# A change to a kernel

A Trainium2 kernel in raw Bass. Each change is traced through the code before it is run; then its result is given, and at the end why.

## The inputs

From the reference program:

~~~python
D_MODEL = 1024
BATCH = 1
SEQ = 512
DEPTH = 1
CHUNK = 64
N_META = 16
Q_BLOCK = 128
EPS = 1e-6
GLA_HEADS = 4
GLA_DK = 64
GLA_DV = 128
GLA_GATE_RANK = 16
GLA_TAU = 16.0
GLA_QK = GLA_HEADS * GLA_DK
GLA_VW = GLA_HEADS * GLA_DV
MLA_HEADS = 4
MLA_Q_RANK = 256
MLA_KV_RANK = 128
MLA_NOPE = 128
MLA_ROPE = 64
MLA_V = 128
MLA_OUT = MLA_HEADS * MLA_V
ROPE_BASE = 10000.0
D_MIX = GLA_VW + MLA_OUT
IN_WIDTHS = (GLA_QK, GLA_QK, GLA_VW, GLA_VW, GLA_GATE_RANK, MLA_Q_RANK, MLA_KV_RANK, MLA_ROPE)
D_IN = sum(IN_WIDTHS)
N_GROUPS = 8
EXPERTS_PER_GROUP = 8
N_EXPERTS = N_GROUPS * EXPERTS_PER_GROUP
TOP_K = 2
D_EXPERT = 512
MOE_BLOCK = 128
HG_HEADS = 8
HG_DK = 64
HG_DV = 64
HG_WIDTH = HG_HEADS * HG_DK
CONV_WIDTH = 512
CONV_K = 3
N_BRANCH = 2
PEER_HEADS = 8
PEER_NKEYS = 128
PEER_N = PEER_NKEYS * PEER_NKEYS
PEER_QDIM = 256
PEER_HALF = PEER_QDIM // 2
PEER_TOPK = 16
PEER_BLOCK = 128
IN_SPLITS = [HG_WIDTH] * 4 + [CONV_WIDTH] * 3 + [N_BRANCH * D_MODEL]
def setup_inputs(seed=0):
    out = dict(first_inputs(seed))
    for name, value in second_inputs(seed + 1).items():
        if name != "x":
            out[name + "_2"] = value
    return out
def setup_inputs(seed=0):
    import zlib
    import numpy as np
    out = dict(_drawn_inputs(seed))
    spreads = {}
    factors = {'mla_q_norm': 4.65,
     'mla_kv_norm': 3.791,
     'router_group_b': 11.61,
     'router_expert_b': 12.656,
     'hg_lb_logits_2': 4.142,
     'hg_out_norm_g_2': 12.171,
     'norm_final_g_2': 23.859,
     'gla_b_a': 3.236,
     'gla_out_norm': 6.238,
     'ffn_norm': 3.574,
     'norm_ffn_g_2': 10.805}
    for name, (base, spread) in spreads.items():
        noise = np.random.default_rng([zlib.crc32(name.encode()), seed]).standard_normal(out[name].shape)
        drawn = base * np.exp(spread * noise) if base else spread * noise
        out[name] = __import__('jax').numpy.asarray(drawn.astype(out[name].dtype))
    for name, factor in factors.items():
        out[name] = (out[name] * factor).astype(out[name].dtype)
    return out
~~~

## The kernel

This version passes the check below. Parts that the changes do not touch are left out, as marked.

~~~python
import math
from contextlib import ExitStack
import numpy as np
import concourse.bass as bass
from concourse import mybir
F32 = mybir.dt.float32
U32 = mybir.dt.uint32
I32 = mybir.dt.int32
ACT = mybir.ActivationFunctionType
ALU = mybir.AluOpType
AX = mybir.AxisListType
P = 128
D = 1024
KD = D // P
# ... lines 15 to 20 left out
MAIN = slice(META, L)
HT = SEQ // 2
FIRST, SECOND = slice(META, META + HT), slice(META + HT, L)
PIECES = (slice(0, META), MAIN)
HALVES = (slice(0, L // 2), slice(L // 2, L))
GLA_H, GLA_DK, GLA_DV, GLA_TAU, GATE_RANK = 4, 64, 128, 16.0, 16
MLA_H, NOPE, ROPE, MLA_V = 4, 128, 64, 128
N_GROUPS, PER_GROUP, D_EXPERT = 8, 8, 512
N_EXPERTS = N_GROUPS * PER_GROUP
KE = D_EXPERT // P
SLOTS = 64
SPILL = (2 * SEQ - 1) // SLOTS
MOE_RING = 9
# ... lines 34 to 39 left out
RING = 10
# ... lines 41 to 43 left out
def _vec(names):
    at = 0
    for name, width in names:
        VEC[name] = slice(at, at + width)
# ... lines 48 to 52 left out
class Chain:
    def __init__(self, engine, sem):
        self.engine, self.sem, self.n = engine, sem, 0
    def __call__(self, instruction):
        self.n += 1
        instruction.then_inc(self.sem, 1)
        self.engine.wait_ge(self.sem, self.n)
class Core:
# ... lines 61 to 64 left out
    def sem(self, name):
        self.sems.append(self.nc.alloc_semaphore(name=name))
        return self.sems[-1]
# ... lines 68 to 73 left out
    def sb(self, name, shape, dt=F32):
        return self.stack.enter_context(self.nc.sbuf_tensor("sb_" + name, shape, dt))
    def stage(self, name):
        return Stage(self, name)
class Stage:
# ... lines 79 to 85 left out
    def sb(self, name, shape, dt=F32):
        return self.stack.enter_context(self.core.nc.sbuf_tensor(f"{self.name}_{name}", shape, dt))
    def sem(self, name):
        return self.core.sem(f"{self.name}_{name}")
U = 4
class Weights:
    def __init__(self, core):
# ... lines 93 to 97 left out
        self.turns, self.loads = 0, 0
# ... lines 99 to 103 left out
def rows_ahead(core, sp, w):
    sp.dma_start(core.w.rows[:], w).then_inc(core.w.rows_ready, 16)
    core.w.loads += 1
# ... lines 107 to 115 left out
FIRST_JOBS = ("T11", "T0", "T1", "T2", "T3", "V4", "V0", "V1", "V2", "V3", "MU", "T10", "T8", "T9", "T4", "T5",
# ... lines 117 to 121 left out
def first_mixer(core, A, y):
    nc, ps, vec, ident = core.nc, core.psum, core.vec, core.ident
    PAIRS, NC, HALF = 2, SEQ // CHUNK, L // 2
    SCALE = float(NOPE + ROPE) ** -0.5
    with core.stage("mix1") as st:
# ... lines 127 to 150 left out
        h, h_in = core.h, [st.sem(f"h{n}") for n in range(KD // 2)]
        ones_set, vec_in, ident_in, n_squared, n_summed, n_inverse, n_root, xn_ready = (
            st.sem(n) for n in ("ones", "vec", "ident", "nsq", "nsum", "ninv", "nroot", "xn"))
        sq = [t1[:, 0, 0:SEQ], t1[:, 1, 0:SEQ], b[:, 0, 0:SEQ], b[:, 1, 0:SEQ]]
        mean = [kd[:, 0, 0:SEQ], kd[:, 1, 0:SEQ], eb[:, 0, 0:SEQ], eb[:, 1, 0:SEQ]]
        (loaded, acts, dves, act_out, dve_out, job_ps, gate_ps, logit, lsig, b_ready, e_ready, kd_ready, k_ready,
         kt_ps, kt_ready, u_ps, state_ready, s_ps, s_ready, o_ps, sq_ready, inv_ready, rs_ready, silu_ready,
         sqk_ready, sqq_ready, invk, invq, rsk, rsq, kvn_ready, qn_ready, y_ready, roped) = (st.sem(n) for n in (
# ... lines 159 to 161 left out
        p_ps, mx, ex, pn, t_ps, t_out, pv_ps, pv_out = (
            st.sem(n) for n in ("psc", "mx", "ex", "pn", "tp", "to", "pvp", "pvo"))
# ... lines 164 to 175 left out
        def free_for(pe, name):
            if at[name] >= 2:
                old = FIRST_JOBS[at[name] - 2]
                if old in BY_VECTOR:
                    pe.wait_ge(dve_out, BY_VECTOR.index(old) + 1)
                else:
                    pe.wait_ge(act_out, act_jobs.index(old) + 1)
# ... lines 183 to 208 left out
        with nc.Block() as block:
            @block.sync
            def _(sp):
# ... lines 212 to 228 left out
            def _(pe):
# ... lines 230 to 277 left out
                def updates():
                    pe.wait_ge(kt_ready, 1)
                    pe.wait_ge(act_out, act_jobs.index("V3") + 1)
                    for p in range(PAIRS):
                        for j in range(1, NC):
                            side = (j - 1) % 2
                            rows = slice(CHUNK * side, CHUNK * side + CHUNK)
# ... lines 285 to 297 left out
                def gla_scores(i):
# ... lines 299 to 303 left out
                    c = slice(META + P * i, META + P * (i + 1))
                    for hd in range(GLA_H):
                        r = slice(64 * (hd % 2), 64 * (hd % 2) + 64)
# ... lines 307 to 309 left out
                def gla_out(hd):
                    if hd == 0:
                        pe.wait_ge(s_ready, 2 * NT)
                    r = slice(64 * (hd % 2), 64 * (hd % 2) + 64)
# ... lines 314 to 368 left out
                def scores(n):
# ... lines 370 to 377 left out
                    r = slice(64 * (hd % 2), 64 * (hd % 2) + 64)
                    qc = slice(P * i, P * (i + 1))
                    for half, c in enumerate(HALVES if i == 3 else (slice(0, keys_of(n)),)):
# ... lines 381 to 409 left out
                pe.wait_ge(core.w.rows_ready, 16 * core.w.loads)
# ... lines 411 to 461 left out
            def _(pool):
                pool.memset(core.ones[:], 1.0).then_inc(ones_set, 1)
            @block.scalar
            def _(act):
# ... lines 466 to 564 left out
            def _(dve):
                step = Chain(dve, dves)
                for half, c in enumerate(HALVES):
                    dve.wait_ge(n_summed, half + 1)
                    step(dve.tensor_scalar(n_mean[:, c], ps[:, half, 0:HALF], 1.0 / D, EPS, ALU.mult, ALU.add))
# ... lines 570 to 694 left out
def route(core, A, y, wr, landed, gathered, T_rows, gates, block_tok, spill):
    nc, ps, ident, h = core.nc, core.psum, core.ident, core.h
# ... lines 697 to 699 left out
    W = 2 * NT
    with core.stage("route") as st:
        router, bias, tri = st.sb("wr", [P, KD, NR]), st.sb("bias", [P, NR]), st.sb("tri", [P, P])
# ... lines 703 to 716 left out
        slf, slots, su, sf = st.sb("slf", [P, W]), st.sb("slots", [P, W], U32), st.sb("su", [P, 2, W], U32), st.sb("sf", [P, 2, W])
# ... lines 718 to 735 left out
        (loaded, wr_ready, added, chunk_ps, logits_ps, logits_out, lg_ps, squared, folded, row_out, inv_ready,
         rs_ready, scaled, saved, own, a_in, a_out, pick_ready, count_ps, rank_ps, hot_ready, table_ps, cleared,
         table_ready) = (st.sem(n) for n in (
             "ld", "wr", "added", "chunk", "lgps", "lgout", "lg", "sq", "fold", "ro", "inv",
# ... lines 740 to 742 left out
        def tokens(i):
            return slice(META + i * P, META + (i + 1) * P)
        with nc.Block() as block:
            @block.sync
            def _(sp):
# ... lines 748 to 752 left out
                for n in range(MOE_RING - 1):
                    sp.dma_start(wr[n], expert_weights(A, n)).then_inc(landed[n], 16)
# ... lines 755 to 759 left out
                sp.dma_start(wr[last], expert_weights(A, last)).then_inc(landed[last], 16)
            @block.tensor
            def _(pe):
# ... lines 763 to 808 left out
            def _(act):
# ... lines 810 to 829 left out
            def _(dve):
# ... lines 831 to 846 left out
                step(dve.tensor_scalar(total[:], total[:], 1.0 / D, EPS, ALU.mult, ALU.add))
# ... lines 848 to 890 left out
                step(dve.tensor_scalar(first, io[:, 0:N_EXPERTS], float(SLOTS), None, ALU.mult))
                step(dve.tensor_scalar(spilt, first, -1.0, float((N_EXPERTS - 1) * SLOTS), ALU.mult, ALU.add))
# ... lines 893 to 895 left out
                step(dve.tensor_scalar(more[:], more[:], SLOTS.bit_length() - 1, None, ALU.logical_shift_right))
                step(dve.tensor_copy(nb, more[:]))
                step(dve.tensor_tensor_scan(nbe, core.ones[:, 0:N_EXPERTS], nb, 0.0, ALU.mult, ALU.add))
                step(dve.tensor_tensor(base, nbe, nb, ALU.subtract))
                step(dve.scalar_tensor_tensor(out=base, in0=base, scalar=float(SLOTS), in1=spilt, op0=ALU.mult, op1=ALU.add))
                dve.wait_ge(rank_ps, 1)
                ranks = ps[:, 6, 0:NT * N_EXPERTS].rearrange("p (i e) -> p i e", e=N_EXPERTS)
                step(dve.tensor_tensor(rank, ranks, first.unsqueeze(1).to_broadcast([P, NT, N_EXPERTS]), ALU.add))
                step(dve.scalar_tensor_tensor(out=over, in0=ranks, scalar=float(SLOTS),
                                              in1=base.unsqueeze(1).to_broadcast([P, NT, N_EXPERTS]), op0=ALU.is_ge, op1=ALU.mult))
                step(dve.tensor_tensor(rank, rank, over, ALU.add))
                step(dve.tensor_tensor(sl.rearrange("p j i e -> p j (i e)"), pick.rearrange("p j i e -> p j (i e)"),
                                       rank.rearrange("p i e -> p (i e)").unsqueeze(1).to_broadcast([P, 2, NT * N_EXPERTS]), ALU.mult))
                step(dve.tensor_reduce(slf[:].rearrange("p (j i) -> p j i", i=NT), sl, AX.X, ALU.add))
                step(dve.tensor_copy(slots[:], slf[:]))
                step(dve.tensor_scalar(su[:, 0], slots[:], P - 1, None, ALU.bitwise_and))
                step(dve.tensor_scalar(su[:, 1], slots[:], 7, None, ALU.logical_shift_right))
                step(dve.tensor_copy(sf[:], su[:]))
                step(dve.tensor_tensor(in_block, io[:, 0:NB].unsqueeze(1).to_broadcast([P, W, NB]),
                                       sf[:, 1].unsqueeze(2).to_broadcast([P, W, NB]), ALU.is_equal))
                step(dve.tensor_tensor(high, in_block.unsqueeze(3).to_broadcast([P, W, NB, 2]),
                                       tok[:].unsqueeze(2).to_broadcast([P, W, NB, 2]), ALU.mult))
                for part in range(2):
                    c = slice(part * W // 2, (part + 1) * W // 2)
                    step(dve.tensor_tensor(low[:, c], order[:].unsqueeze(1).to_broadcast([P, W // 2, P]),
                                           sf[:, 0, c].unsqueeze(2).to_broadcast([P, W // 2, P]), ALU.is_equal))
                    dve.sem_inc(hot_ready, 1)
                step(dve.tensor_copy(ex[:, NS:NS + 1], nbe[:, N_EXPERTS - 1:N_EXPERTS]))
                dve.wait_ge(table_ps, 1)
                step(dve.tensor_scalar(high[:, 0], ps[:, 0, 0:2 * NB].rearrange("p (b o) -> p b o", o=2), float(EMPTY), None, ALU.add))
                dve.tensor_copy(block_tok[:], high[:, 0]).then_inc(table_ready, 1)
                dve.wait_ge(a_out, 1)
                step(dve.tensor_reduce(gsum[:], gd[:], AX.X, ALU.add))
                step(dve.reciprocal(gp[:], gsum[:]))
                step(dve.tensor_scalar(eo[:], ea[:], 1.0, None, ALU.add))
                step(dve.reciprocal(er[:], eo[:]))
                step(dve.tensor_tensor(gates[:, 0], gp[:], er[:], ALU.mult))
                step(dve.tensor_tensor(gates[:, 1], gates[:, 0], ea[:], ALU.mult))
                step(dve.tensor_tensor(le, nbe.unsqueeze(1).to_broadcast([P, NS, N_EXPERTS]),
                                       io[:, 0:NS].unsqueeze(2).to_broadcast([P, NS, N_EXPERTS]), ALU.is_le))
                step(dve.tensor_reduce(ex[:, 0:NS], le, AX.X, ALU.add))
                step(dve.tensor_scalar(ex[:, 0:NS], ex[:, 0:NS], float(N_EXPERTS - 1), None, ALU.min))
                step(dve.tensor_copy(spill[:], ex[0:1, :]))
            @block.gpsimd
            def _(pool):
                for u in range(2):
                    pool.wait_ge(w_used[u], turns + 2)
                    pool.memset(xg[:, u], 0.0).then_inc(cleared, 1)
                pool.wait_ge(table_ready, 1)
                pool.wait_ge(saved, 16 * NT)
                for q in range(2):
                    pool.wait_ge(cleared, q + 1)
                    pool.indirect_dma_start(out=xg[:, q], out_offset=None, in_=T_rows,
                                            in_offset=bass.IndirectOffsetOnAxis(ap=block_tok[:, q, 0:1], axis=0),
                                            bounds_check=SEQ - 1, oob_is_err=False).then_inc(gathered[q], 16)
GATE, UP, DOWN = range(3)
def _weight_order():
    order = []
    for q in range(N_EXPERTS // 2):
        order += [(q, kind, half) for kind in (GATE, UP) for half in range(2)]
        if q >= 1:
            order += [(q - 1, DOWN, half) for half in range(2)]
    return order + [(N_EXPERTS // 2 - 1, DOWN, half) for half in range(2)]
WEIGHT_ORDER = _weight_order()
WEIGHT_AT = {load: n for n, load in enumerate(WEIGHT_ORDER)}
def expert_weights(A, n):
    q, kind, half = WEIGHT_ORDER[n]
    return expert_rows_of(A)[kind][2 * q + half]
def expert_rows_of(A):
    return (A["w_gate"].rearrange("e p k f -> e p (k f)"), A["w_up"].rearrange("e p k f -> e p (k f)"),
            A["w_down"].rearrange("e p k f -> e p (k f)"))
def experts(core, A, wr, landed, gathered, got, work, T_rows, Y_rows, block_tok, spill):
    nc, ps, ident = core.nc, core.psum, core.ident
    F, RING, PAIRS = D_EXPERT, MOE_RING, N_EXPERTS // 2
    S2 = 2 * SLOTS
    gain = core.vec[:, VEC["ffn_dims"]]
    source = expert_rows_of(A)
    uses = PAIRS * 6
    with core.stage("moe") as st:
        idx = st.sb("idx", [S2, 2], U32)
# ... lines 976 to 984 stand in the diff
                                         "gpool", "gpe"))
        def weights(slot, k, width, c0, n):
            return wr[slot][:, k * width + c0:k * width + c0 + n]
        def turn_tokens(pe, u, n, wait):
            pe.wait_ge(gathered[u], wait)
            pe.wait_ge(x_ready, n)
            pe.sem_inc(gate_pe, 1)
            for k in range(KD):
                last = nc.tensor.transpose(ps[:, k // 4, (k % 4) * S2:(k % 4 + 1) * S2], xg[:, u, k::KD], ident[:])
            last.then_inc(turned, 1)
        def into(pe, kind, bank, u, slots, waits):
            for half in range(2):
                pe.wait_ge(landed[slots[half]], waits[half])
            for k in range(KD):
                for half in range(2):
                    r = slice(SLOTS * half, SLOTS * half + SLOTS)
                    last = nc.tensor.matmul(ps[r, bank], xT[:, u, k, r], weights(slots[half], k, F, 0, F),
                                            start=k == 0, stop=k == KD - 1)
            last.then_inc(used[kind], 1)
        def turn_hidden(pe, n):
            pe.wait_ge(hd_ready, n + 1)
            pe.wait_ge(h_ready, n)
            pe.sem_inc(gate_pe, 1)
# ... lines 1008 to 1014 stand in the diff
            pe.wait_ge(yo_ready, 2 * n)
            for b in range(2):
# ... lines 1017 to 1023 stand in the diff
            act.wait_ge(used[UP], n + 1)
            act.wait_ge(hd_ready, n)
            act.activation(sg, ps[:, 2], ACT.Silu).then_inc(sg_ready, 1)
        def result_out(act, u, n, wait):
            act.wait_ge(used[DOWN], n + 1)
            act.wait_ge(stored[u], wait)
            for b in range(2):
                act.activation(yo[:, u, b * 512:(b + 1) * 512], ps[:, 6 + b], ACT.Copy).then_inc(yo_ready, 1)
        def tokens_out(dve, u, n, seen):
            dve.wait_ge(turned, n + 1)
            dve.wait_ge(used[UP], seen)
            dve.tensor_tensor(xT[:, u], ps[:, 0:2].rearrange("p b (k s) -> p (b k) s", s=S2),
                              gain.unsqueeze(2).to_broadcast([P, KD, S2]), ALU.mult).then_inc(x_ready, 1)
        def hidden(dve, n):
# ... lines 1038 to 1053 stand in the diff
                with engine.If(n_spill > b * 2):
                    body(b)
# ... lines 1056 to 1065 stand in the diff
                        e = sp.value_load(spill[0:1, slice_of(b * 2 + half)], min_val=0, max_val=N_EXPERTS - 1)
                        for kind in range(3):
                            sp.dma_start(wr[2 * kind + half], source[kind][e]).then_inc(landed[2 * kind + half], 16)
                spilled(sp, body)
                sp.wait_ge(all_stored, 1)
                placed = Y_rows.rearrange("(j i p) d -> i p j d", j=2, p=P)
                for i in range(NT):
                    sp.dma_start(expert_sums(wr, i), placed[i]).then_inc(got[i], 16)
            @block.gpsimd
            def _(pool):
                def take(q):
                    pool.indirect_dma_start(out=xg[:, q % 2], out_offset=None, in_=T_rows,
                                            in_offset=bass.IndirectOffsetOnAxis(ap=block_tok[:, q, 0:1], axis=0),
                                            bounds_check=SEQ - 1, oob_is_err=False).then_inc(gathered[q % 2], 16)
                for q in range(PAIRS):
                    if q + 2 < PAIRS:
                        pool.wait_ge(turned, q + 1)
                        take(q + 2)
                    pool.wait_ge(yo_ready, 2 * q + 2)
                    pool.indirect_dma_start(out=Y_rows, out_offset=bass.IndirectOffsetOnAxis(ap=block_tok[:, q, 1:2], axis=0),
                                            in_=yo[:, q % 2], in_offset=None,
                                            bounds_check=2 * SEQ - 1, oob_is_err=False).then_inc(stored[q % 2], 16)
                def body(b):
                    pool.wait_ge(turned, b + PAIRS)
                    pool.tensor_copy(idx[:], block_tok[:, slice_of(b + PAIRS)].rearrange("p b o -> p (b o)")).then_inc(idx_ready, 1)
                    pool.wait_ge(idx_ready, b + 1)
                    pool.sem_inc(gate_pool, 1)
                    pool.indirect_dma_start(out=xg[:, 0], out_offset=None, in_=T_rows,
                                            in_offset=bass.IndirectOffsetOnAxis(ap=idx[:, 0:1], axis=0),
                                            bounds_check=SEQ - 1, oob_is_err=False).then_inc(gathered[0], 16)
                    pool.wait_ge(yo_ready, b * 2 + (2 * PAIRS + 2))
                    pool.sem_inc(gate_pool, 1)
                    pool.indirect_dma_start(out=Y_rows, out_offset=bass.IndirectOffsetOnAxis(ap=idx[:, 1:2], axis=0),
                                            in_=yo[:, 0], in_offset=None,
                                            bounds_check=2 * SEQ - 1, oob_is_err=False).then_inc(stored[0], 16)
                    pool.wait_ge(stored[0], (b + PAIRS // 2 + 1) * 16)
                    pool.sem_inc(gate_pool, 1)
                spilled(pool, body)
                for u in range(2):
                    pool.wait_ge(stored[u], 16 * (PAIRS // 2))
                pool.sem_inc(all_stored, 1)
            @block.tensor
            def _(pe):
                turn_tokens(pe, 0, 0, 16)
                for q in range(PAIRS):
                    pe.wait_ge(x_ready, q + 1)
# ... lines 1112 to 1123 stand in the diff
                    pe.wait_ge(x_ready, b + PAIRS + 1)
                    pe.wait_ge(hd_ready, b + PAIRS)
# ... lines 1126 to 1132 stand in the diff
                tokens_out(dve, 0, 0, 0)
                for q in range(PAIRS):
# ... lines 1135 to 1151 stand in the diff
                spilled(act, body)
def slice_of(n):
    return bass.ds(n, 1)
def expert_sums(wr, i):
    return wr[i // 2][:, 2 * D * (i % 2):2 * D * (i % 2 + 1)].rearrange("p (j d) -> p j d", j=2)
def combine(core, A, wr, got, gates):
    nc, ps, ident, vec, h, xn = core.nc, core.psum, core.ident, core.vec, core.h, core.y
    HALF_TOKENS = SEQ // 2
    final, mix2 = vec[:, VEC["final"]], vec[:, VEC["mix2"]]
    with core.stage("comb") as st:
        g = [expert_sums(wr, i) for i in range(NT)]
        sq, spare = wr[2].rearrange("p (k c) -> p k c", c=SEQ), wr[3]
        gains = st.sb("gains", [P, 2, KD])
        square = spare[:, 0:KD * P].rearrange("p (k c) -> p k c", c=P)
        m3, m4, r4 = core.m3, spare[:, KD * P:KD * P + SEQ], spare[:, KD * P + SEQ:KD * P + 2 * SEQ]
        own = st.sem("own")
        (weighed, mixed, t_ps, added, squared, gains_ready, summed, plain, inv4, root4) = (
            st.sem(n) for n in ("weighed", "mixed", "tps", "added", "sq", "gains", "sum", "plain", "inv4", "root4"))
        def tile(x, i):
            return x[:, :, META + i * P:META + (i + 1) * P]
        def half(n):
            return slice(n * HALF_TOKENS, (n + 1) * HALF_TOKENS)
        with nc.Block() as block:
            @block.sync
            def _(sp):
                first_tiles(core, sp, second_weights(A))
                rows_ahead(core, sp, A["w_v2"])
            @block.tensor
            def _(pe):
                def total(n, side, weights, ready):
                    for k in range(KD):
                        last = nc.tensor.matmul(ps[:, 2 * n + side, 0:HALF_TOKENS], weights[k], sq[:, k, half(n)],
                                                start=k == 0, stop=k == KD - 1)
                    last.then_inc(ready, 1)
                for i in range(NT):
                    pe.wait_ge(mixed, i + 1)
                    for k in range(KD):
                        last = nc.tensor.transpose(ps[:, 2 * i + k // 4, (k % 4) * P:(k % 4 + 1) * P],
                                                   g[i][:, 0, k * P:(k + 1) * P], ident[:])
                    last.then_inc(t_ps, 1)
                pe.wait_ge(gains_ready, 1)
                pe.wait_ge(squared, 2)
                total(0, 1, [square[:, k] for k in range(KD)], summed)
                pe.wait_ge(squared, 4)
                total(1, 1, [square[:, k] for k in range(KD)], summed)
                for n in range(2):
                    total(n, 0, [core.ones[:]] * KD, plain)
            @block.scalar
            def _(act):
                def weigh(i):
                    act.wait_ge(got[i], 16)
                    act.activation(g[i][:, 1], g[i][:, 1], ACT.Copy, scale=gates[:, 1, i:i + 1]).then_inc(weighed, 1)
                for i in range(NT):
                    weigh(i)
                for i in range(NT):
                    act.wait_ge(added, i + 1)
                    act.activation(sq[:, :, i * P:(i + 1) * P], tile(h, i), ACT.Square).then_inc(squared, 1)
                for n in range(2):
                    act.wait_ge(inv4, n + 1)
                    act.activation(r4[:, half(n)], m4[:, half(n)], ACT.Sqrt).then_inc(root4, 1)
            @block.vector
            def _(dve):
                step = Chain(dve, own)
                step(dve.tensor_tensor(gains[:, 0], final, final, ALU.mult))
                step(dve.tensor_tensor(gains[:, 1], final, mix2, ALU.mult))
                for k in range(KD):
                    last = dve.tensor_scalar(square[:, k], core.ones[:], gains[:, 0, k:k + 1], EPS, ALU.mult, ALU.add)
                last.then_inc(gains_ready, 1)
                def add(i):
                    dve.wait_ge(t_ps, i + 1)
                    dve.tensor_tensor(tile(h, i), tile(h, i), ps[:, 2 * i:2 * i + 2].rearrange("p b (k c) -> p (b k) c", c=P),
                                      ALU.add).then_inc(added, 1)
                for i in range(NT):
                    dve.wait_ge(got[i], 16)
                    dve.wait_ge(weighed, i + 1)
                    dve.scalar_tensor_tensor(out=g[i][:, 0], in0=g[i][:, 0], scalar=gates[:, 0, i:i + 1],
                                             in1=g[i][:, 1], op0=ALU.mult, op1=ALU.add).then_inc(mixed, 1)
                    if i >= 1:
                        add(i - 1)
                add(NT - 1)
                dve.wait_ge(added, NT)
                def statistics(n):
                    c = half(n)
                    dve.wait_ge(summed, n + 1)
                    step(dve.tensor_scalar(m4[:, c], ps[:, 2 * n + 1, 0:HALF_TOKENS], 1.0 / D, EPS * EPS, ALU.mult, ALU.add))
                    step(dve.reciprocal(m4[:, c], m4[:, c]))
                    dve.sem_inc(inv4, 1)
                def mean(n):
                    c = half(n)
                    dve.wait_ge(plain, n + 1)
                    step(dve.tensor_scalar(m3[:, c], ps[:, 2 * n, 0:HALF_TOKENS], 1.0 / D, EPS, ALU.mult, ALU.add))
                def normalized(n):
                    c, hc = half(n), slice(META + n * HALF_TOKENS, META + (n + 1) * HALF_TOKENS)
# ... lines 1245 to 1255 left out
def first_block(core, A):
    nc = core.nc
    T_rows = nc.dram_tensor("token_rows", (SEQ, D), F32, kind="Internal").ap()
    Y_rows = nc.dram_tensor("expert_rows", (2 * SEQ, D), F32, kind="Internal").ap()
    with core.stage("ffn1") as st:
        y = core.y
        gates = st.sb("gates", [P, 2, NT])
        block_tok, spill = st.sb("block_tok", [2 * SLOTS, MOE_BLOCKS // 2, 2], U32), st.sb("spill", [1, SPILL + 2], U32)
        first_mixer(core, A, y)
        with core.stage("ffn1w") as s2:
            ring = s2.sb("w", [P, MOE_RING - 1, KD * D_EXPERT])
            wr = [ring[:, n] for n in range(MOE_RING - 1)] + [core.w.rows[:].rearrange("p k c -> p (k c)")]
            landed = [s2.sem(f"landed{n}") for n in range(MOE_RING)]
            got = [s2.sem(f"got{n}") for n in range(NT)]
            gathered = [s2.sem(f"gathered{u}") for u in range(2)]
            route(core, A, y, wr, landed, gathered, T_rows, gates, block_tok, spill)
            experts(core, A, wr, landed, gathered, got, y, T_rows, Y_rows, block_tok, spill)
            combine(core, A, wr, got, gates)
# ... lines 1274 to 1279 left out
def first_search(core):
# ... lines 1281 to 1283 left out
    weights = room[:, 2048:4096].rearrange("p (s k c) -> p s k c", s=2, k=KD)
    return keys, q, room[:, 1792:2048], weights
def second_mixer(core, A, ya1, halo):
    nc, ps, vec, ident = core.nc, core.psum, core.vec, core.ident
    NC, NL = SEQ // CHUNK, len(LEVELS) + 1
    with core.stage("mix2") as st:
# ... lines 1290 to 1302 left out
        F = st.sb("F", [P, 2, KH, SEQ])
        Q, K = st.sb("Q", [P, 2, KH, SEQ]), st.sb("K", [P, 2, KH, SEQ])
# ... lines 1305 to 1308 left out
        query_in, raw, query_ps = (st.sem(n) for n in ("qin", "raw", "qps"))
# ... lines 1310 to 1312 left out
        (loaded, dves, pools, lb_in, lb_out, sig, forget, logf, b_ready, e_ready, k_ready, q_act, v_ps, copied, g_act,
         kt_ps, kt_out, u_ps, state_ready, cleared, d_ready, f_ready, ql, kl, s_ps, s_out, o_ps, sq_ready, ss_ps,
         mean_out, inv_ready, rs_ready, silu_g, y_ready, conv_done, sig_a, sig_b, merged, added, next_sq, next_ss, next_inv,
         next_root) = (st.sem(n) for n in (
# ... lines 1317 to 1320 left out
        inv3, root3 = st.sem("inv3"), st.sem("root3")
# ... lines 1322 to 1328 left out
        with nc.Block() as block:
            @block.sync
            def _(sp):
# ... lines 1332 to 1344 left out
            def _(pe):
# ... lines 1346 to 1355 left out
                def values():
                    pe.wait_ge(core.w.rows_ready, 16 * core.w.loads)
# ... lines 1358 to 1369 left out
                def updates():
                    pe.wait_ge(kt_out, NT)
                    pe.wait_ge(copied, 2 * KH + NT)
                    for j in range(NC - 1):
                        i, r = j // 2, slice(CHUNK * (j % 2), CHUNK * (j % 2) + CHUNK)
                        for hd in range(HG_H):
                            c = slice(HG_D * hd, HG_D * hd + HG_D)
                            o = slice(HG_D * (hd % 2), HG_D * (hd % 2) + HG_D)
# ... lines 1378 to 1380 left out
                def level(n, tiles=range(NT)):
# ... lines 1382 to 1386 left out
                    for i in tiles:
# ... lines 1388 to 1390 left out
                        c = slice(P * i, P * (i + 1))
                        for hd in range(HG_H):
                            r = slice(64 * (hd % 2), 64 * (hd % 2) + 64)
# ... lines 1394 to 1398 left out
                def outputs():
                    pe.wait_ge(s_out, 2 * NL * NT)
                    for p in range(KH):
                        for i in range(NT):
                            for half in range(2):
                                r = slice(64 * half, 64 * half + 64)
                                c = slice((2 * p + half) * HG_D, (2 * p + half + 1) * HG_D)
# ... lines 1406 to 1494 left out
            def _(act):
# ... lines 1496 to 1570 left out
            def _(pool):
# ... lines 1572 to 1598 left out
            def _(dve):
# ... lines 1600 to 1709 left out
                step(dve.tensor_scalar(next_mean, ps[:, 6, 0:HT], 1.0 / D, EPS, ALU.mult, ALU.add))
# ... lines 1711 to 1719 left out
def _jobs():
# ... lines 1721 to 1724 left out
    for j in range(3 * KH + LATE):
        JOBS_AT.setdefault(4 + 7 * j // 4, []).append(("conv", j) if j < 3 * KH else ("late", j - 3 * KH))
# ... lines 1727 to 1734 left out
TILES_ORDER = [("query", m) for m in range(2, 6)] + [job for b in sorted(JOBS_AT) for job in JOBS_AT[b] if job[0] in ("query", "conv", "late")]
# ... lines 1736 to 1743 left out
def peer(core, A, late, halo, out):
    nc, ps, ident, h = core.nc, core.psum, core.ident, core.h
    hn = core.y
    xn = core.y[:, :, HT:]
    H, K = PEER_H, TOPK
    LOW = -3.0e38
    PICKS, BATCH, GROUPS = H * K, 2, 2 * NT * PEER_H // 2
    BATCHES, PER = NT * PICKS // BATCH, K // BATCH
    DIAGS = 4
    with core.stage("peer") as st:
        ring = st.sb("ring", [P, RING, 2 * D])
# ... lines 1755 to 1775 left out
        conv_copied, conv_done = st.sem("convc"), st.sem("convd")
        hr = core.w.rows[:].rearrange("p (i b) c -> p i (b c)", b=2)
        gain = gb[:, 0:KD // 2].rearrange("p k c -> p (k c)")
        res = late[:, 0].rearrange("p k c -> p (k c)")
        ya1, yb1 = late[:, 0], late[:, 1]
# ... lines 1781 to 1784 left out
        first_keys, first_q, first_rs, _ = first_search(core)
        scaled = st.sem("scaled")
        BANK = (0, 2, 6, 0)
        (loaded, own, q_out, s_ps, s_out, r_ps, r_out, picked, e_in, e_out, dotted, gelued, mixed, diagonal, spent,
         squared, meaned, rooted, done, saved, gain_in, gated, sig_a, sig_b, merged, added, late_sq, late_ss, late_inv,
         late_root, hn_ready) = (
            st.sem(n) for n in ("ld", "own", "qo", "sp", "so", "rp", "ro", "pick", "ei", "eo", "dot", "gelu", "mix",
                                "diag", "spent", "sq", "mean", "root", "done", "saved", "gain", "gated", "sga", "sgb", "merged", "added", "lsq", "lss", "linv",
            "lroot", "hn"))
        landed = [st.sem(f"row{n}") for n in range(RING)]
        half_sum, half_squared = st.sem("hsum"), st.sem("hsq")
# ... lines 1796 to 1805 left out
        with nc.Block() as block:
            @block.sync
            def _(sp):
                def result_out(i):
                    sp.wait_ge(done, i + 1)
                    sp.dma_start(out[i], res).then_inc(saved, 16)
                sp.dma_start(keys[:], A["keys"]).then_inc(loaded, 16)
                sp.dma_start(io[:], A["iota16"]).then_inc(loaded, 16)
                for n, (name, m) in enumerate(TILES_ORDER):
                    if n >= U:
# ... lines 1816 to 1818 left out
                        if (name, m) == ("query", QUERIES + 10):
                            result_out(0)
                            result_out(1)
                        sp.wait_ge(w_used[n % U], turns + n // U)
                        sp.dma_start(core.w.tiles[:, n % U], late_weights(A, name, m)).then_inc(w_ready[n % U], 16)
                result_out(2)
# ... lines 1825 to 1829 left out
            def _(pool):
                for n in range(NT * PICKS):
                    g, slot = n // K, n % RING
# ... lines 1833 to 1835 left out
                    if n >= RING:
                        pool.wait_ge(spent, n - RING + 1)
                    pool.indirect_dma_start(out=ring[:, slot], out_offset=None, in_=A["peer_uv"],
                                            in_offset=bass.IndirectOffsetOnAxis(ap=pick[:, i, j:j + 1], axis=0)
                                            ).then_inc(landed[slot], 16)
            @block.tensor
            def _(pe):
# ... lines 1843 to 1899 left out
                def gate_product(m):
                    u = arrive("late", m)
# ... lines 1902 to 1908 left out
                def branches(m):
                    u = arrive("late", BR + m)
# ... lines 1911 to 1919 left out
                def result(m):
                    u = arrive("late", OUT + m)
# ... lines 1922 to 1947 left out
                for b in range(BATCHES):
# ... lines 1949 to 1970 left out
                    for x in range(BATCH):
                        if b == LAST:
                            pe.wait_ge(diagonal, BATCH * b + x + 1)
                        slot = (b * BATCH + x) % RING
                        end = j + x == PICKS - 1
                        for c in range(2):
                            last = nc.tensor.matmul(ps[:, BANK[i] + c], diag[:, b % DIAGS, x], ring[:, slot, D + 512 * c:D + 512 * (c + 1)],
# ... lines 1978 to 1983 left out
            def _(act):
# ... lines 1985 to 2001 left out
                def gate_out(m):
                    n = place_of["late", m]
# ... lines 2004 to 2072 left out
                for b in range(BATCHES):
# ... lines 2074 to 2078 left out
                    for name, m in JOBS_AT.get(b - 2, ()):
# ... lines 2080 to 2087 left out
                        elif name == "late" and m < BR:
# ... lines 2089 to 2091 left out
                    for name, m in JOBS_AT.get(b - 4, ()):
                        if name == "late" and m >= OUT:
# ... lines 2094 to 2106 left out
            def _(dve):
# ... lines 2108 to 2147 left out
                def products(b):
# ... lines 2149 to 2151 left out
                    for x in range(BATCH):
# ... lines 2153 to 2155 left out
                        dve.wait_ge(landed[n % RING], 16 * (n // RING + 1))
                        dve.tensor_tensor_reduce(ring[:, n % RING, 0:D], ring[:, n % RING, 0:D], hr[:, i], 1.0, 0.0, ALU.mult, ALU.add,
# ... lines 2158 to 2168 left out
                def last_finish():
                    i = NT - 1
                    dve.wait_ge(half_squared, 1)
                    step(dve.tensor_scalar(tail[:, 2:3], tail[:, 0:1], 1.0 / D, EPS, ALU.mult, ALU.add))
                    dve.wait_ge(half_squared, 2)
                    step(dve.scalar_tensor_tensor(out=stat[:, i, 1:2], in0=tail[:, 1:2], scalar=1.0 / D, in1=tail[:, 2:3],
# ... lines 2175 to 2189 left out
                def finish(i):
                    dve.wait_ge(squared, i + 1)
                    step(dve.tensor_scalar(stat[:, i, 1:2], stat[:, i, 0:1], 1.0 / D, EPS, ALU.mult, ALU.add))
# ... lines 2193 to 2213 left out
                def merge(m):
                    n = place_of["late", BR + m]
# ... lines 2216 to 2222 left out
                def add(m):
                    n = place_of["late", OUT + m]
                    dve.wait_ge(w_used[n % U], turns + n // U + 1)
                    dve.tensor_tensor(h[:, m, SECOND], h[:, m, SECOND], ps[:, 6 + m % 2, 0:HT], ALU.add).then_inc(added, 1)
                def normalize():
                    dve.wait_ge(late_ss, 1)
                    step(dve.tensor_scalar(mean, ps[:, 6, 0:HT], 1.0 / D, EPS, ALU.mult, ALU.add))
# ... lines 2230 to 2242 left out
                for b in range(BATCHES):
# ... lines 2244 to 2252 left out
                    for name, m in JOBS_AT.get(b - 2, ()):
                        if name == "conv" and m % 3 == 2:
                            convolved(m // 3)
                        elif name == "late" and BR <= m < OUT:
                            merge(m - BR)
                        elif name == "late" and m >= OUT:
# ... lines 2259 to 2266 left out
def program(nc, A, out):
    with ExitStack() as stack:
# ... lines 2269 to 2273 left out
        with core.stage("second") as st:
            late = st.sb("late", [P, 2, KH, HT])
            halo = st.sb("halo", [P, LINE])[:, 0:2 * KH].rearrange("p (a b) -> p a b", b=2)
            second_mixer(core, A, late[:, 0], halo)
            core.recycle()
            peer(core, A, late, halo, out)
# ... lines 2280 to 2286 left out
def constants():
# ... lines 2288 to 2300 left out
    half = ROPE // 2
# ... lines 2302 to 2315 left out
    for slot in range(P):
        side, r, e = slot // SLOTS, slot % SLOTS // 8, slot % 8
        order[SLOTS * side + 8 * e + (r // 2 + 4 * (r % 2) + e // 2) % 8] = slot
# ... lines 2319 to 2322 left out
def lay_out(i):
# ... lines 2324 to 2328 left out
    low = np.zeros((D, P - ROPE), np.float32)
# ... lines 2330 to 2344 left out
    a["w_down"] = i["expert_w_down"][0].reshape(N_EXPERTS, P, KE, D)
# ... lines 2346 to 2355 left out
    a["final2_rows"] = np.broadcast_to(i["norm_final_g_2"], (P, D))
# ... lines 2357 to 2364 left out
def kernel(**inputs):
# ... lines 2366 to 2370 left out
    for name, a in laid.items():
        a = np.ascontiguousarray(a)
        arrays[f"in_{name}"] = a
        args[name] = nc.dram_tensor(f"in_{name}", a.shape, mybir.dt.from_np(a.dtype), kind="ExternalInput").ap()
    out = nc.dram_tensor("out_dram", (NT, P, D), F32, kind="ExternalOutput").ap()
# ... lines 2376 to 2378 left out
    return np.ascontiguousarray(np.asarray(got).reshape(1, SEQ, D))
~~~

## The check

Each version is built for the chip and then run in the instruction-level simulator with its race detector on. The run must end, and the outputs must be finite and agree with the reference within bounds. A version can fail by a data race, a semaphore race, a deadlock, NaN or inf, wrong values, a read of memory that it has not written, or a refusal by the build. The simulator fills memory that was never written with NaN and refuses most reads of bytes that still belong to an earlier tile.

## Change 1, to the kernel above

~~~diff
--- before.py
+++ after.py
@@ -976,9 +976,10 @@
         xg = core.w.tiles[:, 0:2].rearrange("p u k c -> p u (k c)")
         xT = work[:, 0:4].rearrange("p (u a) (k s) -> p u (a k) s", u=2, s=S2)
         sg, hd = work[:, 4], work[:, 5]
-        hT = st.sb("hT", [P, KE, S2])
+        hT = st.sb("hT", [P, 2, KE, S2])
         yo = core.w.tiles[:, 2:4].rearrange("p u k c -> p u (k c)")
         stored, all_stored = [st.sem(f"ys{u}") for u in range(2)], st.sem("all")
+        late_down = {(q, k): st.sem(f"late{q}_{k}") for q in (PAIRS - 2, PAIRS - 1) for k in range(KE)}
         used = [st.sem(n) for n in ("gate", "up", "down")]
         (turned, x_ready, sg_ready, hd_ready, h_turned, h_ready, yo_ready, idx_ready, gate_pool,
          gate_pe) = (st.sem(n) for n in ("xps", "xT", "sg", "hd", "hps", "hT", "yo", "idx",
@@ -1008,7 +1009,7 @@
             for k in range(KE):
                 last = nc.tensor.transpose(ps[:, 4, k * S2:(k + 1) * S2], hd[:, k::KE], ident[:])
             last.then_inc(h_turned, 1)
-        def down(pe, n, slots, waits):
+        def down(pe, n, h, slots, waits):
             for half in range(2):
                 pe.wait_ge(landed[slots[half]], waits[half])
             pe.wait_ge(h_ready, n + 1)
@@ -1017,7 +1018,18 @@
                 for k in range(KE):
                     for half in range(2):
                         r = slice(SLOTS * half, SLOTS * half + SLOTS)
-                        last = nc.tensor.matmul(ps[r, 6 + b], hT[:, k, r], weights(slots[half], k, D, b * 512, 512),
+                        last = nc.tensor.matmul(ps[r, 6 + b], hT[:, h, k, r], weights(slots[half], k, D, b * 512, 512),
+                                                start=k == 0, stop=k == KE - 1)
+            last.then_inc(used[DOWN], 1)
+        def late_downs(pe, q, slots):
+            pe.wait_ge(h_ready, q + 1)
+            pe.wait_ge(yo_ready, 2 * q)
+            for k in range(KE):
+                pe.wait_ge(late_down[q, k], 32)
+                for b in range(2):
+                    for half in range(2):
+                        r = slice(SLOTS * half, SLOTS * half + SLOTS)
+                        last = nc.tensor.matmul(ps[r, 6 + b], hT[:, q % 2, k, r], weights(slots[half], k, D, b * 512, 512),
                                                 start=k == 0, stop=k == KE - 1)
             last.then_inc(used[DOWN], 1)
         def activate(act, n):
@@ -1038,16 +1050,16 @@
             dve.wait_ge(sg_ready, n + 1)
             dve.wait_ge(h_turned, n)
             dve.tensor_tensor(hd, ps[:, 3], sg, ALU.mult).then_inc(hd_ready, 1)
-        def hidden_out(dve, n):
+        def hidden_out(dve, n, h, seen):
             dve.wait_ge(h_turned, n + 1)
-            dve.wait_ge(used[DOWN], n)
-            dve.tensor_copy(hT[:], ps[:, 4].rearrange("p (k s) -> p k s", s=S2)).then_inc(h_ready, 1)
+            dve.wait_ge(used[DOWN], seen)
+            dve.tensor_copy(hT[:, h], ps[:, 4].rearrange("p (k s) -> p k s", s=S2)).then_inc(h_ready, 1)
         def slots_of(q, kind):
             return [WEIGHT_AT[q, kind, half] % RING for half in range(2)]
         def waits_of(q, kind):
             return [16 * (WEIGHT_AT[q, kind, half] // RING + 1) for half in range(2)]
         SPILLS = (SPILL + 1) // 2
-        LOADED = [len(range(slot, uses, RING)) for slot in range(RING)]
+        LOADED = [len(range(slot, uses - 4, RING)) for slot in range(RING)]
         def spilled(engine, body):
             n_spill = engine.value_load(spill[0:1, SPILL + 1:SPILL + 2], min_val=0, max_val=SPILL + 1)
             with engine.Fori(0, SPILLS) as b:
@@ -1056,10 +1068,19 @@
         with nc.Block() as block:
             @block.sync
             def _(sp):
-                for n in range(RING, uses):
+                for n in range(RING, uses - 4):
                     old, kind, _ = WEIGHT_ORDER[n - RING]
                     sp.wait_ge(used[kind], old + 1)
                     sp.dma_start(wr[n % RING], expert_weights(A, n)).then_inc(landed[n % RING], 16)
+                for q in (PAIRS - 2, PAIRS - 1):
+                    loads = [WEIGHT_AT[q, DOWN, half] for half in range(2)]
+                    for n in loads:
+                        old, kind, _ = WEIGHT_ORDER[n - RING]
+                        sp.wait_ge(used[kind], old + 1)
+                    for k in range(KE):
+                        c = slice(k * D, (k + 1) * D)
+                        for n in loads:
+                            sp.dma_start(wr[n % RING][:, c], expert_weights(A, n)[:, c]).then_inc(late_down[q, k], 16)
                 def body(b):
                     sp.wait_ge(used[DOWN], b + PAIRS)
                     for half in range(2):
@@ -1112,12 +1133,13 @@
                     pe.wait_ge(hd_ready, q)
                     into(pe, GATE, 2, q % 2, slots_of(q, GATE), waits_of(q, GATE))
                     into(pe, UP, 3, q % 2, slots_of(q, UP), waits_of(q, UP))
-                    if q >= 1:
-                        down(pe, q - 1, slots_of(q - 1, DOWN), waits_of(q - 1, DOWN))
+                    if 1 <= q < PAIRS - 1:
+                        down(pe, q - 1, (q - 1) % 2, slots_of(q - 1, DOWN), waits_of(q - 1, DOWN))
                     if q + 1 < PAIRS:
                         turn_tokens(pe, (q + 1) % 2, q + 1, 16 * ((q + 1) // 2 + 1))
                     turn_hidden(pe, q)
-                down(pe, PAIRS - 1, slots_of(PAIRS - 1, DOWN), waits_of(PAIRS - 1, DOWN))
+                for q in (PAIRS - 2, PAIRS - 1):
+                    late_downs(pe, q, slots_of(q, DOWN))
                 def body(b):
                     waits = [(b + LOADED[slot] + 1) * 16 for slot in range(6)]
                     turn_tokens(pe, 0, b + PAIRS, (b + PAIRS // 2 + 1) * 16)
@@ -1126,7 +1148,7 @@
                     into(pe, GATE, 2, 0, (0, 1), waits[0:2])
                     into(pe, UP, 3, 0, (2, 3), waits[2:4])
                     turn_hidden(pe, b + PAIRS)
-                    down(pe, b + PAIRS, (4, 5), waits[4:6])
+                    down(pe, b + PAIRS, 0, (4, 5), waits[4:6])
                 spilled(pe, body)
             @block.vector
             def _(dve):
@@ -1135,17 +1157,19 @@
                     hidden(dve, q)
                     if q + 1 < PAIRS:
                         tokens_out(dve, (q + 1) % 2, q + 1, q)
-                    hidden_out(dve, q)
+                    hidden_out(dve, q, q % 2, max(q - 1, 0))
                 def body(b):
                     tokens_out(dve, 0, b + PAIRS, b + PAIRS)
                     hidden(dve, b + PAIRS)
-                    hidden_out(dve, b + PAIRS)
+                    hidden_out(dve, b + PAIRS, 0, b + PAIRS)
                 spilled(dve, body)
             @block.scalar
             def _(act):
                 for q in range(PAIRS):
                     activate(act, q)
-                    result_out(act, q % 2, q, 16 * (q // 2))
+                    if q >= 1:
+                        result_out(act, (q - 1) % 2, q - 1, 16 * ((q - 1) // 2))
+                result_out(act, (PAIRS - 1) % 2, PAIRS - 1, 16 * ((PAIRS - 1) // 2))
                 def body(b):
                     activate(act, b + PAIRS)
                     result_out(act, 0, b + PAIRS, (b + PAIRS // 2) * 16)
~~~

### Trace

**Step 1. The hunks.**
- H1: `hT` gains a second half (`[P, 2, KE, S2]`, 2048 bytes more per partition). Eight semaphores `late_down[q, k]` appear for q = 30, 31 and k = 0..3.
- H2, H3: `down` takes `h`. The new `late_downs` multiplies k-outermost into banks 6 and 7, waiting on one semaphore per k.
- H4: `hidden_out` takes `h` and `seen`. `LOADED` counts to `uses - 4`.
- H5: SP stops the ring at `uses - 4` and issues the last four loads as 16 column pieces.
- H6, H7: PE moves down(30) behind turn_hidden(31) and uses `late_downs` for 30 and 31. The spill body passes h = 0.
- H8: DVE passes `q % 2, max(q - 1, 0)`. ACT delays result_out by one turn.

**Step 2. Are the last four loads really the DOWNs of 30 and 31?** `WEIGHT_ORDER` has 4 entries for q = 0, 6 for each of q = 1..31, and 2 at the end: 4 + 186 + 2 = 192 = `uses`. Turn q starts at 4 + 6(q-1), so q = 31 starts at 184. Entries 184..187 are its GATE and UP, 188 and 189 are DOWN 30, and 190 and 191 are DOWN 31. The ring loop ends at 187, so all four are covered once. Slots modulo 9 are 8, 0, 1, 2.

**Step 3. Is each slot free when its pieces are written?** The old entries are n - 9: 179 = (30, GATE, 1), 180 = (30, UP, 0), 181 = (30, UP, 1), 182 = (29, DOWN, 0). SP waits `used[GATE]` >= 31, `used[UP]` >= 31 twice, and `used[DOWN]` >= 30. Each increment sits on the last matmul of its phase, and the Trainium skill's TensorE page says matmuls start and complete in program order, so these counts mean the earlier reads are done. Turn 31's GATE and UP occupy slots 4..7, which the pieces do not touch.

**Step 4. Can SP hang on those waits?** `used[DOWN]` reaches 30 with down(29), issued at PE turn q = 30 because `1 <= q < PAIRS - 1` admits 30. For the ring loop, load 185 waits on entry 176 (28, DOWN), that is `used[DOWN]` >= 29, supplied at turn 29. None of this depends on `late_downs`.

**Step 5. The pieces and their semaphores.** A slot has 4096 columns. `c = slice(k * D, (k + 1) * D)` gives 0..1023 up to 3072..4095. `weights(slots[half], k, D, b * 512, 512)` reads k·1024 + b·512 for 512 columns, inside piece k. Two DMAs, one per half, add 16 each, and PE waits 32, the full total. The Trainium skill's DMA page warns that intermediate counts of two DMAs sharing a semaphore prove nothing; here only the total is awaited, and each semaphore serves one (q, k). `slots_of(30, DOWN)` = 8, 0 and `slots_of(31, DOWN)` = 1, 2 match the destinations.

**Step 6. Does interleaving four accumulation groups break the sums?** In `late_downs`, the k = 0 matmuls start (bank 6, partitions 0..63), (6, 64..127), (7, 0..63), (7, 64..127). The PSUM page makes the cleared region one bank by the quadrants written: quadrants 0-1 and 2-3 are separate, as are the banks. No region is started twice in one q, so k = 1..3 add correctly. Operands are SBUF to PSUM, 512 fp32 columns, one bank each.

**Step 7. hT's two halves.** DVE turn q writes half q % 2 after `used[DOWN]` >= max(q-1, 0). At q = 0 and 1 both halves are fresh. At q = 2 it needs 1, so down(0), the reader of half 0, is done. At q = 31 it needs 30, so down(29), reader of half 1, is done, and that count arrives at PE turn 30. PE reads half (q-1) % 2 in `down(q - 1)` and q % 2 in `late_downs`: 30 takes half 0 and 31 takes half 1. `h_ready` >= q + 1 covers the write. In the spill, half 0 is rewritten after `used[DOWN]` >= 32.

**Step 8. Does PE turn 31 reach `late_downs`?** turn_hidden(31) needs `hd_ready` >= 32, hence sg_ready 32, hence activate(31). Had ACT kept result_out(30) in front of activate(31) there could be trouble; the new loop runs activate(31) first, then result_out(30). activate(31) needs `used[UP]` >= 32 and `hd_ready` >= 31, both before. turn_hidden(31) also needs `h_ready` >= 31, from hidden_out(30), which waits `used[DOWN]` >= 29. late_downs(30) then needs `yo_ready` >= 60: result_out(29) runs at ACT turn 30 on `used[DOWN]` >= 30. late_downs(31) needs 62 from result_out(30), which needs only `used[DOWN]` 31. The chain runs out.

**Step 9. ACT's middle turns and the stores.** At q = 10 ACT does activate(10), then result_out(9) with u = 1, wait 16·4 = 64. Earlier stores on side 1 are turns 1, 3, 5, 7, four of them, so yo's old content is out. PE down(10) at turn 11 waits `yo_ready` >= 20, ten results read out, so banks 6 and 7 are not written under ACT's read. Pool issues take(q + 2) before waiting `yo_ready` 2q + 2. turn_tokens(31) needs take(31) from Pool turn 29, behind `yo_ready` 58, that is result_out(28), reached at ACT turn 29 with down(28). No cycle.

**Step 10. Banks 2, 3, 4 under the new order.** PE turn q waits `hd_ready` >= q before GATE, which follows ACT's read of bank 2 and DVE's of bank 3. turn_hidden(31) rewrites bank 4 after `h_ready` >= 31, so hidden_out(30) has read it. activate's `hd_ready` wait still protects `sg`.

**Step 11. The spill counts.** `LOADED` for slots 0..5 is len(range(slot, 188, 9)) = 21, matching `landed` now that loads 189..191 raise other semaphores. The body waits (b + 22)·16. SP's body waits `used[DOWN]` >= 32 = 30 downs + 2 late ones, so slots 0..5 are free and all late pieces have been waited on by PE. Down 29, the last on `landed`, waits 16·(182 // 9 + 1) = 336 = 21·16 on slot 2, which agrees.

**Step 12. What follows.** `expert_sums` writes wr[0] and wr[1] after `all_stored`, which follows 16 stores per side, yo_ready 64 and `used[DOWN]` 32. That orders the late pieces and late_downs(31) ahead.

**Step 13. Space and semaphores.** The whole SBUF total cannot be formed because tiles are left out. hT and idx now need about 4104 bytes in their stage; the route stage, live beside the same ring, already shows about 3300 bytes in the printed tiles with others left out, so the moe stage need not be the peak. Eight more semaphores against the 256 on the core, of which some are reserved: the recycling lines are left out, and the printed stages up to `combine` name roughly 140.

**Step 14. Weighing.** Every moved wait has its increment earlier in some engine's order, and every shared buffer is guarded. The riskiest new access is the piecewise write of slot 2 by load 191 and its read in late_downs(31); `sp.wait_ge(used[kind], old + 1)` and `pe.wait_ge(late_down[q, k], 32)` close it. The remaining doubt is unseen space or semaphore budgets. The forecast is a pass.

Verdict before the run: it passes the check (chance of passing: 91 in 100).

### Result

The version passed the check. It also gave the right result on a Trainium2 chip.

## Why change 1 passed

A near version deadlocked:

~~~text
DeadlockException: Deadlock detected!
simulate(): machine quiescent with 5 timeline(s) still parked — deadlock:
  Core 0: ACT waits for PE, PE waits for DVE, DVE waits for ACT.
  The program has branches, so an instruction said to be still to come may never run.
  Core 0: ACT is stuck at I-5766 (EventSemaphore, just before kernel.py:1043): moe_down (Sem215) is 30 and must be >= 31. PE I-5090 (Matmult, kernel.py:1032) would add 1, but comes 21 instructions after I-5064, where PE is stuck; 2 more instructions would add to it.
[cut]
~~~

From that version to this one:

~~~diff
--- before.py
+++ after.py
@@ -1168,5 +1168,7 @@
                 for q in range(PAIRS):
                     activate(act, q)
-                    result_out(act, q % 2, q, 16 * (q // 2))
+                    if q >= 1:
+                        result_out(act, (q - 1) % 2, q - 1, 16 * ((q - 1) // 2))
+                result_out(act, (PAIRS - 1) % 2, PAIRS - 1, 16 * ((PAIRS - 1) // 2))
                 def body(b):
                     activate(act, b + PAIRS)
~~~

The riskiest point is the end of the expert loop. `down(30)` has left PE's turn 31 and now runs as `late_downs(30)`, after `turn_hidden(pe, 31)`. That call waits `hd_ready` >= 32. DVE's `hidden(31)` supplies the count only after `sg_ready` >= 32, which `activate(act, 31)` raises.

So ACT must issue `activate(31)` before anything that needs the result of `down(30)`. The lines `activate(act, q)`, then `if q >= 1:` with `result_out(act, (q - 1) % 2, q - 1, ...)`, keep that order: `result_out(30)` follows `activate(31)`.

The near version called `result_out(act, q % 2, q, 16 * (q // 2))` straight after `activate(act, q)`. At q = 30 it waits `used[DOWN]` >= 31. Its message says just that: `moe_down (Sem215) is 30 and must be >= 31`, and the next matmul that would raise it comes 21 instructions after the one where PE is stuck. The cycle printed, ACT on PE, PE on DVE, DVE on ACT, closes through `hd_ready` and `sg_ready`; those two names are likely, read from the code, since the part of the message shown names only the semaphore for ACT.

The rule comes from the code: each engine issues its own instructions in order, and an early wait holds back the later increment. Turns up to 29 escape because `down(q)` then runs in PE's turn q + 1 before `turn_hidden(q + 1)`.

The trace in hindsight. The forecast was right. Step 8 decided it: it follows `turn_hidden(31)` back through `hd_ready` 32 and `sg_ready` 32 to `activate(31)` and names the ACT order that avoids the cycle. Its "there could be trouble" understates the near order, whose deadlock is certain, as the run shows.

The recount of steps 2 to 12 (192 entries, slots 8, 0, 1, 2, 21 loads for slots 0 to 5, 336 on slot 2) agrees. 

Step 13 rested on left-out lines: the SBUF total, the recycling of semaphores and "roughly 140" could not be counted in full. The pass settles these for the build, and the chip run confirms the values.

To carry over. When a consumer-producing step such as a down projection is moved behind a later wait on one engine, walk the other engines' order at the last turns and check that none waits for its result before issuing what that later wait needs.
